# Depth of the shared scratch tag in the gated-recurrence pool, used by the head groups and the query/key normalisation

A Trainium2 kernel in Tile, reviewed for correctness before it was run.

## The reference

~~~python
import jax, jax.numpy as jnp
from jax import lax
import numpy as np
D_MODEL = 2048
BATCH = 1
SEQ = 256
DEPTH = 1
HG_HEADS = 8
HG_KDIM = 128
HG_VDIM = 128
HG_QF = HG_HEADS * HG_KDIM
HG_WIDTH = HG_HEADS * HG_VDIM
HG_CHUNK = 64
AT_HEADS = 16
AT_KV_HEADS = 2
AT_HEAD_DIM = 64
AT_GROUP = AT_HEADS // AT_KV_HEADS
AT_WIDTH = AT_HEADS * AT_HEAD_DIM
AT_KV_WIDTH = AT_KV_HEADS * AT_HEAD_DIM
WINDOW = 128
BLOCK = 128
D_FF = 4 * D_MODEL
EPS = 1e-6
SPLIT_SIZES = (HG_QF, HG_QF, HG_WIDTH, HG_WIDTH, AT_WIDTH, AT_KV_WIDTH, AT_KV_WIDTH, D_MODEL, D_MODEL)
D_IN = sum(SPLIT_SIZES)
kernel_name = "hybrid_hgrn2_swa_sink_gated"
def rmsnorm(x, g):
    xf = x.astype(jnp.float32)
    y = xf * lax.rsqrt(jnp.mean(xf * xf, axis=-1, keepdims=True) + EPS)
    return (y * g.astype(jnp.float32)).astype(x.dtype)
def alibi_slopes(n):
    return jnp.asarray(2.0 ** (-8.0 * (np.arange(n, dtype=np.float32) + 1.0) / n), dtype=jnp.float32)
def hgrn2(q, f_logit, i, lb):
    bsz, t_len, _ = q.shape
    n_chunks = t_len // HG_CHUNK
    c = HG_CHUNK
    lb = lb.astype(jnp.float32)
    qf = jax.nn.silu(q.astype(jnp.float32))
    fg = lb + (1.0 - lb) * jax.nn.sigmoid(f_logit.astype(jnp.float32))
    kf = 1.0 - fg
    logf = jnp.log(fg)
    def chunks(a, d):
        return a.reshape(bsz, n_chunks, c, HG_HEADS, d).transpose(0, 1, 3, 2, 4)
    q_c = chunks(qf, HG_KDIM)
    k_c = chunks(kf, HG_KDIM)
    g_c = chunks(logf, HG_KDIM)
    v_c = chunks(i.astype(jnp.float32), HG_VDIM)
    cum = jnp.cumsum(g_c, axis=3)
    ref = cum[:, :, :, c // 2 - 1:c // 2]
    a = jnp.einsum('bnhck,bnhsk->bnhcs', q_c * jnp.exp(cum - ref), k_c * jnp.exp(ref - cum))
    causal = jnp.tril(jnp.ones((c, c), dtype=bool))
    a = jnp.where(causal, a, 0.0)
    o_intra = jnp.einsum('bnhcs,bnhsv->bnhcv', a, v_c)
    last = cum[:, :, :, -1:]
    q_out = q_c * jnp.exp(cum)
    k_state = k_c * jnp.exp(last - cum)
    decay_last = jnp.exp(last[:, :, :, 0, :])
    def step(state, xs):
        qo, ks, vs, dl = xs
        o = jnp.einsum('bhck,bhkv->bhcv', qo, state)
        state = dl[..., None] * state + jnp.einsum('bhck,bhcv->bhkv', ks, vs)
        return state, o
    xs = (jnp.moveaxis(q_out, 1, 0), jnp.moveaxis(k_state, 1, 0),
          jnp.moveaxis(v_c, 1, 0), jnp.moveaxis(decay_last, 1, 0))
    s0 = jnp.zeros((bsz, HG_HEADS, HG_KDIM, HG_VDIM), jnp.float32)
    _, o_inter = lax.scan(step, s0, xs)
    o = o_intra + jnp.moveaxis(o_inter, 0, 1)
    return o.transpose(0, 1, 3, 2, 4).reshape(bsz, t_len, HG_HEADS, HG_VDIM)
def swa_sinks(q, k, v, sinks):
    bsz, t_len = q.shape[0], q.shape[1]
    nb = t_len // BLOCK
    qb = q.reshape(bsz, nb, BLOCK, AT_KV_HEADS, AT_GROUP, AT_HEAD_DIM)
    pad = jnp.zeros((bsz, BLOCK, AT_KV_HEADS, AT_HEAD_DIM), k.dtype)
    def band(a):
        ap = jnp.concatenate([pad, a], axis=1).reshape(bsz, nb + 1, BLOCK, AT_KV_HEADS, AT_HEAD_DIM)
        return jnp.concatenate([ap[:, :-1], ap[:, 1:]], axis=2)
    kb = band(k)
    vb = band(v)
    scale = AT_HEAD_DIM ** -0.5
    s = jnp.einsum('bnqhgd,bnkhd->bnhgqk', qb, kb).astype(jnp.float32) * scale
    qi = jnp.arange(BLOCK)[:, None]
    kj = jnp.arange(2 * BLOCK)[None, :]
    dist = qi + BLOCK - kj
    in_band = (dist >= 0) & (dist < WINDOW)
    blk = jnp.arange(nb)[:, None, None]
    valid = in_band[None] & ((blk > 0) | (kj[None] >= BLOCK))
    slopes = alibi_slopes(AT_HEADS)
    bias = -slopes[:, None, None] * dist.astype(jnp.float32)[None]
    s = s + bias.reshape(AT_KV_HEADS, AT_GROUP, BLOCK, 2 * BLOCK)[None, None]
    s = jnp.where(valid[None, :, None, None], s, -jnp.inf)
    sink = sinks.astype(jnp.float32).reshape(AT_KV_HEADS, AT_GROUP)[None, None, :, :, None, None]
    m = jnp.maximum(jnp.max(s, axis=-1, keepdims=True), sink)
    p = jnp.exp(s - m)
    p = p / (jnp.sum(p, axis=-1, keepdims=True) + jnp.exp(sink - m))
    o = jnp.einsum('bnhgqk,bnkhd->bnqhgd', p.astype(v.dtype), vb)
    return o.reshape(bsz, t_len, AT_WIDTH)
def setup_inputs(seed: int = 0) -> dict:
    key = jax.random.key(seed)
    ks = jax.random.split(key, 14)
    f32 = jnp.float32
    L = DEPTH
    return {
        "x": jax.random.normal(ks[0], (BATCH, SEQ, D_MODEL), f32),
        "norm_mix": 1.0 + 0.1 * jax.random.normal(ks[1], (L, D_MODEL), f32),
        "w_in": jax.random.normal(ks[2], (L, D_MODEL, D_IN), f32) * D_MODEL ** -0.5,
        "lb_logits": 0.5 * jax.random.normal(ks[3], (L, HG_QF), f32),
        "hg_norm": 1.0 + 0.1 * jax.random.normal(ks[4], (L, HG_VDIM), f32),
        "q_norm": 1.0 + 0.1 * jax.random.normal(ks[5], (L, AT_HEAD_DIM), f32),
        "k_norm": 1.0 + 0.1 * jax.random.normal(ks[6], (L, AT_HEAD_DIM), f32),
        "sinks": 0.5 * jax.random.normal(ks[7], (L, AT_HEADS), f32),
        "w_hg_out": jax.random.normal(ks[8], (L, HG_WIDTH, D_MODEL), f32) * HG_WIDTH ** -0.5,
        "w_at_out": jax.random.normal(ks[9], (L, AT_WIDTH, D_MODEL), f32) * AT_WIDTH ** -0.5,
        "w_out": jax.random.normal(ks[10], (L, D_MODEL, D_MODEL), f32) * D_MODEL ** -0.5,
        "norm_ffn": 1.0 + 0.1 * jax.random.normal(ks[11], (L, D_MODEL), f32),
        "w_up": jax.random.normal(ks[12], (L, D_MODEL, D_FF), f32) * D_MODEL ** -0.5,
        "w_down": jax.random.normal(ks[13], (L, D_FF, D_MODEL), f32) * (0.5 * D_FF ** -0.5),
    }
def reference(x, norm_mix, w_in, lb_logits, hg_norm, q_norm, k_norm, sinks,
              w_hg_out, w_at_out, w_out, norm_ffn, w_up, w_down):
    bsz, t_len, _ = x.shape
    lbp = jax.nn.softmax(lb_logits.astype(jnp.float32), axis=0)
    lower_bounds = jnp.cumsum(lbp, axis=0) - lbp[0:1]
    offsets = [int(v) for v in np.cumsum(SPLIT_SIZES)[:-1]]
    for l in range(DEPTH):
        h = rmsnorm(x, norm_mix[l])
        z = h @ w_in[l]
        hq, hf, hi, hgate, aq, ak, av, g_hg, g_at = jnp.split(z, offsets, axis=-1)
        o_hg = hgrn2(hq, hf, hi, lower_bounds[l]).astype(x.dtype)
        o_hg = rmsnorm(o_hg, hg_norm[l]) * jax.nn.silu(hgate.reshape(bsz, t_len, HG_HEADS, HG_VDIM))
        y_hg = o_hg.reshape(bsz, t_len, HG_WIDTH) @ w_hg_out[l]
        qa = rmsnorm(aq.reshape(bsz, t_len, AT_HEADS, AT_HEAD_DIM), q_norm[l])
        ka = rmsnorm(ak.reshape(bsz, t_len, AT_KV_HEADS, AT_HEAD_DIM), k_norm[l])
        va = av.reshape(bsz, t_len, AT_KV_HEADS, AT_HEAD_DIM)
        y_at = swa_sinks(qa, ka, va, sinks[l]) @ w_at_out[l]
        mixed = jax.nn.sigmoid(g_hg) * y_hg + jax.nn.sigmoid(g_at) * y_at
        x = x + mixed @ w_out[l]
        h2 = rmsnorm(x, norm_ffn[l])
        x = x + jnp.square(jax.nn.relu(h2 @ w_up[l])) @ w_down[l]
    return x
_drawn_inputs = setup_inputs
def setup_inputs(seed=0):
    import zlib
    import numpy as np
    out = dict(_drawn_inputs(seed))
    spreads = {}
    factors = {'q_norm': 3.847, 'k_norm': 3.766, 'sinks': 36.931}
    for name, (base, spread) in spreads.items():
        noise = np.random.default_rng([zlib.crc32(name.encode()), seed]).standard_normal(out[name].shape)
        drawn = base * np.exp(spread * noise) if base else spread * noise
        out[name] = __import__('jax').numpy.asarray(drawn.astype(out[name].dtype))
    for name, factor in factors.items():
        out[name] = (out[name] * factor).astype(out[name].dtype)
    return out
~~~

## The kernel before

This version deadlocked:

~~~text
DeadlockException: Deadlock detected!
Tile nq_q1_2444 (needed by I-2447, InstTensorTensor from kernel.py::545) is waiting for a slot of tag 'g2' of pool 'hg' (bufs=9); all of that tag's slots are held by d1_3_2375, d2_3_2376, en_3_2404, kf_3_2241, lf_3_2207, nh_q1_2445, nv_q0_2407, r_nq0_2439, t_nq0_2440.
Tile raw45_2623 (needed by I-2624, InstDMACopy from kernel.py::100) is waiting for a slot of tag 'raw' of pool 'raws' (bufs=4); all of that tag's slots are held by raw41_2344, raw42_2409, raw43_2485, raw44_2554.
Tile hi85_2556 (needed by I-2557, InstTensorCopy from kernel.py::105) is waiting for a slot of tag 'hi' of pool 'split' (bufs=4); all of that tag's slots are held by hi81_2411, hi82_2448, hi83_2487, hi84_2516.
If the tiles on a line above must be live at the same time, raise bufs= for their tag or give some of them another tag.
  line 979, in kernel: with tile.TileContext(nc) as tc:
~~~

Parts that the change does not touch are left out, as marked.

~~~python
import math
from contextlib import ExitStack
import numpy as np
import concourse.bass as bass
import concourse.tile as tile
from concourse import mybir
from concourse._compat import with_exitstack
F32 = mybir.dt.float32
F32R = mybir.dt.float32r
I32 = mybir.dt.int32
AF = mybir.ActivationFunctionType
ALU = mybir.AluOpType
AX = mybir.AxisListType
PSUM = bass.MemoryType.PSUM
P = 128
T = 256
D = 2048
KT = D // P
EPS = 1e-6
HG_HEADS = 8
AT_HEADS = 16
CHUNK = 64
D_FF = 8192
LN2 = math.log(2.0)
N_IN = 74
N_UP = D_FF // P
N_DOWN = D_FF // P
C_ID, C_DIST, C_MASK = 0, 128, 512
R_ONES, R_BLK = 0, 128
C_W = 640
R_W = 256
P_NM, P_NF, P_LB, P_HGN, P_QN, P_KN, P_SINK = 0, 16, 32, 40, 41, 42, 43
P_W = 59
# ... lines 34 to 48 left out
):
    nc = tc.nc
    ctx.enter_context(tc.manual_schedule())
    big = ctx.enter_context(tc.tile_pool(name="big", bufs=1))
    big.tile([P, 224], F32, name="pad0")
    raws = ctx.enter_context(tc.tile_pool(name="raws", bufs=4))
    split = ctx.enter_context(tc.tile_pool(name="split", bufs=3))
    ev = ctx.enter_context(tc.tile_pool(name="ev", bufs=2))
    base = ctx.enter_context(tc.tile_pool(name="base", bufs=1))
    psm = ctx.enter_context(tc.tile_pool(name="psm", bufs=4, space=PSUM))
    pss = ctx.enter_context(tc.tile_pool(name="pss", bufs=4, space=PSUM))
# ... lines 60 to 68 left out
    S_MIX = N_IN
    S_OUT = S_MIX + KT
    S_FF = S_OUT + KT
    S_END = len(chunks)
    AHEAD = 3
    N_START = 4
    T_START = 12
    START_LEAD = 4
    dg = base.tile([P, 2, 2, P], F32R, name="dg")
    cr = base.tile([P, R_W], F32R, name="cr")
    rstd = base.tile([P, T], F32, name="rstd")
    consts = base.tile([P, C_W], F32, name="consts")
    params = base.tile([P, 64], F32, name="params")[:, 0:P_W]
    lb = base.tile([P, HG_HEADS], F32, name="lb")
    omlb = base.tile([P, HG_HEADS], F32, name="omlb")
    kn8 = base.tile([P, 8], F32, name="kn8")[:, 0:1]
    r1 = base.tile([P, 8], F32, name="r1")[:, 0:2]
    sm = base.tile([P, 4, 2], F32, name="sm")
    base.tile([P, 24], F32, name="pad")
# ... lines 88 to 90 left out
    dist = consts[:, C_DIST : C_DIST + 384]
    mask = consts[:, C_MASK : C_MASK + P].bitcast(I32)
    hgn = params[:, P_HGN : P_HGN + 1]
    qng = params[:, P_QN : P_QN + 1]
    kng = params[:, P_KN : P_KN + 1]
    raw_of, hi_of, lo_of = {}, {}, {}
    def load(i):
        if i < S_END:
            raw_of[i] = raws.tile([P, KT, P], F32, tag="raw", name=f"raw{i}")
            nc.sync.dma_start(raw_of[i], chunks[i])
    def split_hi(h):
        i, q = divmod(h, 2)
        if N_START <= i < S_END:
            hi = hi_of[h] = split.tile([P, 8, P], F32R, tag="hi", bufs=4, name=f"hi{h}")
            nc.scalar.copy(hi, raw_of[i][:, 8 * q : 8 * q + 8, :])
    def split_lo(h):
        i, q = divmod(h, 2)
        if N_START <= i < S_END:
            lo = lo_of[h] = split.tile([P, 8, P], F32R, tag="lo", bufs=3, name=f"lo{h}")
# ... lines 110 to 140 left out
    def psum_main(i):
        return psm.tile([P, 2 * T], F32, tag="mm", name=f"mm{i}")
    def psum_side(n):
        return pss.tile([P, 512], F32, tag="sd", name=n)
    def total(ps, n):
        t = ev.tile([P, T], F32, tag="t", name=f"t{n}")
        s = ev.tile([P, T], F32, tag="s", bufs=3, name=f"s{n}")
        nc.scalar.copy(t, ps[:, T : 2 * T])
        nc.vector.tensor_add(s, ps[:, 0:T], t)
        return s
    def mean_eps(ps, n, v):
        nc.vector.tensor_scalar(v, ps, 1.0 / n, EPS, ALU.mult, ALU.add)
        return v
    def rsqrt_start(v, new, name):
        r, t = new(f"r_{name}"), new(f"t_{name}")
        nc.scalar.activation(r, v, AF.Ln)
        nc.scalar.activation(r, r, AF.Exp, scale=-0.5)
        nc.scalar.activation(t, r, AF.Square)
        return v, r, t
    def rsqrt_finish(v, r, t):
        nc.vector.scalar_tensor_tensor(t, t, -0.5, v, ALU.mult, ALU.mult)
        nc.vector.scalar_tensor_tensor(r, t, 1.5, r, ALU.add, ALU.mult)
        return r
    pools = {}
    def open_pool(name, bufs):
        st = ExitStack()
        pools[name] = (st, st.enter_context(tc.tile_pool(name=name, bufs=bufs)))
        return pools[name][1]
    def close_pool(name):
        pools.pop(name)[0].close()
    pe_side, post = {}, {}
    def at_pe(s, f):
        pe_side.setdefault(s, []).append(f)
    def at_post(s, f):
        post.setdefault(s, []).append(f)
    acts = {}
    def new_act(key, tag):
        acts[key] = big.tile([P, KT, 2, T], F32R, tag=tag, name=key)
        return acts[key]
    hT = new_act("hT", "A")
    xs = big.tile([P, KT, 2, T], F32, tag="C", name="xs")
    xv = xs[:, :, 0, :]
    xtok = xs[:, :, 1, :]
    nc.scalar.preload_act_table(AF.Exp)
    nc.scalar.dma_start(params, par)
    ap_pool = open_pool("aq", 1)
    aqz = ap_pool.tile([P, 8, T], F32, name="aqz")
    akz = ap_pool.tile([P, T], F32, name="akz")
    avz = ap_pool.tile([P, T], F32, name="avz")
    avt = ap_pool.tile([P, 2, P], F32, name="avt")
    start = open_pool("start", 6)
    cr0 = aqz[:, 0, :]
    raw0 = [start.tile([P, KT, P], F32, bufs=1, name=f"raw{i}") for i in range(N_START)]
    def load_x(lo, hi):
        nc.sync.dma_start(xv[:, lo:hi, :], x[:, lo:hi, :])
    def load_w(i, q):
        nc.sync.dma_start(raw0[i][:, 4 * q : 4 * q + 4, :], chunks[i][:, 4 * q : 4 * q + 4, :])
    load_x(0, 1)
    load_w(0, 0)
    load_x(1, 4)
    for i in range(1, N_START):
        load_w(i, 0)
    for q in range(1, 4):
        load_x(4 * q, 4 * q + 4)
        for i in range(N_START):
            load_w(i, q)
    load(N_START)
    load(N_START + 1)
    for t in range(2):
        nc.sync.dma_start(xtok[:, 8 * t : 8 * t + 8, :], x_tok[t].rearrange("p (m c) -> p m c", m=8))
    nc.sync.dma_start(cr0, csr)
    nc.sync.dma_start(consts, cst)
    load(N_START + 2)
    def x_part(lo, hi):
        for k in range(lo, hi):
            g = params[:, P_NM + k : P_NM + k + 1]
            nc.scalar.activation(hT[:, k, 0, :], xv[:, k, :], AF.Copy, scale=g)
            nc.vector.scalar_tensor_tensor(
                hT[:, k, 1, :], xv[:, k, :], g, hT[:, k, 0, :].bitcast(F32), ALU.mult, ALU.subtract
            )
    units = [(i, q) for q in range(4) for i in range(N_START)]
    start_w = {}
    def start_split(n):
        if n >= len(units):
            return
        i, q = units[n]
        if i == 0 and q > 0:
            x_part(4 * q, 4 * q + 4)
        src = raw0[i][:, 4 * q : 4 * q + 4, :]
        hi = start.tile([P, 4, P], F32R, tag="shi", name=f"shi{n}")
        lo = start.tile([P, 4, P], F32R, tag="slo", name=f"slo{n}")
        nc.scalar.copy(hi, src)
        nc.vector.tensor_sub(lo, src, hi.bitcast(F32))
        start_w[n] = hi, lo
    x_part(0, 1)
    start_split(0)
    x_part(1, 4)
    for n in range(1, START_LEAD):
        start_split(n)
    def constants():
        nc.vector.tensor_copy(cr, cr0)
        nc.vector.tensor_scalar(kn8, kng, 0.125, None, ALU.mult)
    def lower_bounds():
        logit = params[:, P_LB : P_LB + HG_HEADS]
        nc.vector.tensor_sub(lb, logit, logit)
        nc.scalar.activation(lb, lb, AF.Exp)
        nc.scalar.preload_act_table(AF.Sqrt)
        nc.vector.reciprocal(omlb, lb)
        nc.vector.tensor_mul(lb, lb, omlb)
        nc.vector.tensor_sub(lb, lb, lb)
        nc.vector.tensor_scalar(omlb, lb, -1.0, 1.0, ALU.mult, ALU.add)
    def sums(ps, lhsT, hi, lo):
        nc.tensor.matmul(ps, lhsT=lhsT, rhs=hi, start=True, stop=False)
        nc.tensor.matmul(ps, lhsT=lhsT, rhs=lo, start=False, stop=True)
    def norm_tok(total_sq, r):
        v, q = sm[:, 1, :], sm[:, 2, :]
        nc.vector.tensor_scalar(v, total_sq, 1.0 / D, EPS, ALU.mult, ALU.add)
        nc.scalar.activation(q, v, AF.Sqrt)
        nc.vector.reciprocal(r, q)
        nc.vector.tensor_mul(q, r, r)
        nc.vector.tensor_mul(q, q, v)
        nc.vector.tensor_scalar(q, q, -0.5, 1.5, ALU.mult, ALU.add)
        nc.vector.tensor_mul(r, r, q)
        for t in range(2):
            nc.scalar.activation(dg[:, 0, t, :], ident, AF.Copy, scale=r[:, t : t + 1])
            nc.vector.scalar_tensor_tensor(
                dg[:, 1, t, :], ident, r[:, t : t + 1], dg[:, 0, t, :].bitcast(F32), ALU.mult, ALU.subtract
            )
    norm_ps = {}
    def norm_pe(name):
        ps = norm_ps[name] = psum_side(f"rstd{name}")
        sums(ps[:, 0:T], ones, *(dg[:, a].rearrange("p t c -> p (t c)") for a in range(2)))
    def norm_post(name):
        nc.scalar.copy(rstd, norm_ps[name][:, 0:T])
    def squares(t):
        part = xtok[:, 8 * t : 8 * t + 8, :]
        nc.scalar.activation(part, part, AF.Square, accum_out=sm[:, 0, t : t + 1])
    at_post(7, lambda: squares(0))
    at_post(8, lambda: squares(1))
    at_post(8, lower_bounds)
    at_post(9, constants)
    at_post(9, lambda: norm_tok(sm[:, 0, :], r1))
    at_pe(10, lambda: norm_pe("1"))
    at_post(11, lambda: norm_post("1"))
    evac = {}
    def evac_z(ps, n, dst):
        s = total(ps, n)
        nc.gpsimd.tensor_mul(dst, s, rstd)
    hg = {}
    def to_hgrn():
        close_pool("start")
        hg["pool"] = hp = open_pool("hg", 1)
        hg["aT"] = [hp.tile([P, 4, P], F32, name=f"aT{i}") for i in range(2)]
        for t in hg["aT"]:
            nc.gpsimd.memset(t, 0.0)
    HG_AT = (0, 12, 18, 28)
    HG_LATE = (1, 0, 4, 0)
    S_V = (8, 24)
    vts = {}
    def evac_v(ps, n):
        v = vts[n] = hg["pool"].tile([P, 2, 512], F32, tag="vt", name=f"vt_{n}")
        for t in range(2):
            nc.scalar.activation(v[:, t, :], ps[t], AF.Copy, scale=r1[:, t : t + 1])
    for n in range(2):
        evac[S_V[n] + 3] = [(1, 0, lambda ps, i, n=n: evac_v(ps, n))]
    def group(g):
        b = HG_AT[g]
        H = (2 * g, 2 * g + 1)
        st = {}
        def g2(n):
            return hg["pool"].tile([P, 2, T], F32, tag="g2", bufs=9, name=f"{n}_{g}")
        def g2r(n):
            return hg["pool"].tile([P, 4, P], F32R, tag="g2", bufs=9, name=f"{n}_{g}")
        def zt():
            if "z" not in st:
                st["z"] = hg["pool"].tile([P, 6, T], F32, tag="z", bufs=2, name=f"z_{g}")
            return st["z"]
        def vtok(t, i):
            o = (2 * (g % 2) + i) * P
            return vts[g // 2][:, t, o : o + P]
        for j in range(6):
            evac[b + j] = [(1, 0, lambda ps, n, j=j: evac_z(ps, n, zt()[:, j, :]))]
        def post_sig():
            z = zt()
            sg = st["sg"] = hg["pool"].tile([P, 4, T], F32, tag="sg", name=f"sg_{g}")
            nc.scalar.activation(z[:, 0:2, :], z[:, 0:2, :], AF.Sigmoid)
            nc.scalar.activation(sg, z[:, 2:6, :], AF.Sigmoid)
        def post_fg():
            z = zt()
            for i, h in enumerate(H):
                nc.vector.tensor_scalar(
                    z[:, i, :], z[:, i, :], omlb[:, h : h + 1], lb[:, h : h + 1], ALU.mult, ALU.add
                )
            small = st["small"] = hg["pool"].tile([P, 2, T], I32, tag="g2", bufs=9, name=f"small_{g}")
            nc.vector.tensor_scalar(small, z[:, 0:2, :], 2.0**-60, None, ALU.is_lt)
        def post_ln():
            fg = zt()[:, 0:2, :]
            lf, lfb = g2("lf"), g2("lfb")
            nc.scalar.activation(lfb, fg, AF.Ln, scale=2.0**62)
            nc.scalar.activation(lf, fg, AF.Ln)
            nc.scalar.preload_act_table_set("natural_log_exp_and_others")
            st.update(lf=lf, lfb=lfb)
        def post_guard():
            z = zt()
            nc.gpsimd.tensor_scalar(st["lfb"], st["lfb"], -62.0 * LN2, None, ALU.add)
            kf = st["kf"] = g2("kf")
            nc.gpsimd.tensor_scalar(kf, z[:, 0:2, :], -1.0, 1.0, ALU.mult, ALU.add)
            nc.gpsimd.tensor_mul(z[:, 2:6, :], z[:, 2:6, :], st["sg"])
        def scan_view():
            return st["lf"].rearrange("p i (c a r) -> p (i c) a r", c=4, a=8)
        def post_pick():
            nc.vector.copy_predicated(st["lf"], st["small"], st["lfb"])
        def post_runs():
            v = scan_view()
            for r in range(1, 8):
                nc.vector.tensor_add(v[:, :, :, r], v[:, :, :, r], v[:, :, :, r - 1])
        def post_scan():
            v = scan_view()
            for a in range(1, 8):
                nc.vector.tensor_add(v[:, :, a, 7], v[:, :, a, 7], v[:, :, a - 1, 7])
            nc.vector.tensor_add(
                v[:, :, 1:8, 0:7], v[:, :, 1:8, 0:7], v[:, :, 0:7, 7:8].broadcast_to([P, 8, 7, 7])
            )
        def chunked(t):
            return t.rearrange("p i (c r) -> p (i c) r", c=4)
        def post_diff():
            c = chunked(st["lf"])
            d1, d2 = st["d1"], st["d2"] = g2("d1"), g2("d2")
            nc.vector.tensor_sub(chunked(d1), c, c[:, :, 31:32].broadcast_to([P, 8, CHUNK]))
            nc.gpsimd.tensor_sub(chunked(d2), c[:, :, 63:64].broadcast_to([P, 8, CHUNK]), c)
        def post_exp1():
            en = st["en"] = g2("en")
            nc.scalar.activation(en, st["d1"], AF.Exp, scale=-1.0)
            nc.scalar.activation(st["d1"], st["d1"], AF.Exp)
        def post_exp2():
            nc.scalar.activation(st["lf"], st["lf"], AF.Exp)
            nc.scalar.activation(st["d2"], st["d2"], AF.Exp)
        def post9():
            z, kf = zt(), st["kf"]
            q4 = z[:, 2:4, :].rearrange("p i (c r) -> p i c r", c=4)
            k4, grow, rest = (t.rearrange("p i (c r) -> p i c r", c=4) for t in (kf, st["lf"], st["d2"]))
            qq, kk, cross, carry = (g2(n) for n in ("qq", "kk", "cross", "carry"))
            x4 = cross.rearrange("p a (i t c) -> p a i t c", i=2, t=2)
            y4 = carry.rearrange("p a (i t c) -> p a i t c", i=2, t=2)
            nc.vector.tensor_mul(qq, z[:, 2:4, :], st["d1"])
            nc.vector.tensor_mul(kk, kf, st["en"])
            nc.gpsimd.tensor_mul(x4[:, 1], k4[:, :, 0::2, :], rest[:, :, 0::2, :])
            nc.gpsimd.tensor_mul(y4[:, 0, :, 1, :], k4[:, :, 1, :], rest[:, :, 1, :])
            nc.vector.tensor_mul(x4[:, 0], q4[:, :, 1::2, :], grow[:, :, 1::2, :])
            nc.gpsimd.tensor_mul(y4[:, 1, :, 0, :], q4[:, :, 2, :], grow[:, :, 2, :])
            wide = [P, 2, CHUNK]
            nc.gpsimd.tensor_mul(y4[:, 0, :, 0, :], x4[:, 1, :, 0, :], grow[:, :, 1, 63:64].broadcast_to(wide))
            nc.gpsimd.tensor_mul(y4[:, 1, :, 1, :], x4[:, 0, :, 1, :], grow[:, :, 2, 63:64].broadcast_to(wide))
            st.update(
                qq=qq,
                kk=kk,
                x4=x4,
                y4=carry.rearrange("p a (i c) -> p a i c", i=2),
            )
        def pe10():
            psk = psum_side(f"kst_{g}")
            psa = psum_side(f"a_{g}")
            x4, y4 = st["x4"], st["y4"]
            for t in range(2):
                for i in range(2):
                    o = (2 * t + i) * P
                    for r in range(2):
                        tok = slice(t * P + r * CHUNK, t * P + (r + 1) * CHUNK)
                        nc.tensor.matmul(
                            psa[r * CHUNK : (r + 1) * CHUNK, o + r * CHUNK : o + (r + 1) * CHUNK],
                            lhsT=st["kk"][:, i, tok],
                            rhs=st["qq"][:, i, tok],
                            start=True,
                            stop=True,
                        )
                    nc.tensor.matmul(
                        psa[0:CHUNK, o + CHUNK : o + P], lhsT=x4[:, 1, i, t, :], rhs=x4[:, 0, i, t, :], start=True, stop=True
                    )
            for i in range(2):
                nc.tensor.transpose(psk[:, i * P : (i + 1) * P], y4[:, 0, i, :], ident)
            st.update(psk=psk, psa=psa)
        def post10():
            aT = hg["aT"][g % 2]
            kst = st["kst"] = hg["pool"].tile([P, 2, P], F32, tag="kst", name=f"kst_{g}")
            nc.scalar.copy(kst, st["psk"][:, 0:T].rearrange("p (n c) -> p n c", n=2))
            psa = st["psa"].rearrange("p (n c) -> p n c", n=4)
            for r in range(2):
                rows, cols = slice(r * CHUNK, (r + 1) * CHUNK), slice(r * CHUNK, P)
                nc.vector.copy_predicated(
                    aT[rows, :, cols],
                    mask[rows, cols].unsqueeze(1).broadcast_to([CHUNK, 4, P - r * CHUNK]),
                    psa[rows, :, cols],
                )
            st["aT"] = aT
        def pe11():
            ps = st["psS"] = psum_side(f"kv_{g}")
            for i in range(2):
                nc.tensor.matmul(
                    ps[:, i * P : (i + 1) * P], lhsT=st["kst"][:, i, :], rhs=vtok(0, i), start=True, stop=True
                )
        def post11():
            S = st["S"] = hg["pool"].tile([P, 2, P], F32, tag="S", name=f"S_{g}")
            nc.scalar.copy(S, st["psS"][:, 0:T].rearrange("p (n c) -> p n c", n=2))
        def pe12():
            ps = psum_side(f"o_{g}")
            for i in range(2):
                for t in range(2):
                    o = i * T + t * P
                    nc.tensor.matmul(
                        ps[:, o : o + P],
                        lhsT=vtok(t, i),
                        rhs=st["aT"][:, 2 * t + i, :],
                        start=True,
                        stop=t == 0,
                    )
                nc.tensor.matmul(ps[:, o : o + P], lhsT=st["S"][:, i, :], rhs=st["y4"][:, 1, i, :], start=False, stop=True)
            st["pso"] = ps
        def post12():
            o = st["o"] = hg["pool"].tile([P, 2, T], F32, tag="o", name=f"o_{g}")
            sq = st["sq"] = g2("osq")
            hi = st["sqh"] = g2r("osqh")
            ps = st["pso"].rearrange("p (i t) -> p i t", i=2)
            nc.scalar.activation(hi.rearrange("p n c -> p (n c)"), st["pso"], AF.Square)
            nc.vector.tensor_copy(o, ps)
            nc.gpsimd.tensor_mul(sq, o, o)
            nc.gpsimd.tensor_mul(o, o, zt()[:, 4:6, :])
        def post12b():
            lo = st["sql"] = g2r("osql")
            flat = "p i t -> p (i t)"
            nc.vector.tensor_sub(
                lo.rearrange("p n c -> p (n c)"),
                st["sq"].rearrange(flat),
                st["sqh"].rearrange("p n c -> p (n c)").bitcast(F32),
            )
        def pe13():
            ps = psum_side(f"oms_{g}")
            sums(ps, ones, *(st[n].rearrange("p n c -> p (n c)") for n in ("sqh", "sql")))
            st["psn"] = ps
        def post13():
            st["v"] = mean_eps(st["psn"].rearrange("p (i t) -> p i t", i=2), P, g2("ov"))
        def post13b():
            st["r"] = rsqrt_start(st["v"], g2, f"o{g}")
        def post14():
            o = st["o"]
            r = rsqrt_finish(*st["r"])
            nc.vector.scalar_tensor_tensor(o, o, hgn, r, ALU.mult, ALU.mult)
        def post15():
            split_act(acts["oact"][:, 2 * g : 2 * g + 2], st["o"])
        for kind, off, f in (
            (at_post, 13, post_sig),
            (at_post, 14, post_fg),
            (at_post, 15, post_ln),
            (at_post, 16, post_guard),
            (at_post, 17, post_pick),
            (at_post, 18, post_runs),
            (at_post, 19, post_scan),
            (at_post, 20, post_diff),
            (at_post, 21, post_exp1),
            (at_post, 22, post_exp2),
            (at_post, 23, post9),
            (at_pe, 25, pe10),
            (at_post, 26, post10),
            (at_pe, 27, pe11),
            (at_post, 28, post11),
            (at_pe, 29, pe12),
            (at_post, 30, post12),
            (at_post, 31, post12b),
            (at_pe, 32, pe13),
            (at_post, 33, post13),
            (at_post, 34, post13b),
            (at_post, 36, post14),
            (at_post, 37, post15),
        ):
            kind(2 * b + off + HG_LATE[g], f)
    for g in range(4):
        group(g)
    gp = {}
    def to_gates():
        close_pool("hg")
        gp["gates"] = open_pool("gates", 1)
        gp["g"] = gp["gates"].tile([P, 2, 2 * D], F32, name="gates_t")
        gp["at"] = open_pool("at", 2)
        gp["kd"] = gp["at"].tile([P, 2, 2, T], F32R, bufs=1, name="kd")
    S_AK, S_AV, S_AQ, S_G = 6, 7, 34, 42
    T_GATES = 91
    evac[S_AK] = [(1, 0, lambda ps, n: evac_z(ps, n, akz))]
    evac[S_AV] = [(1, 0, lambda ps, n: evac_z(ps, n, avz))]
    for j in range(8):
        evac[S_AQ + j] = [(1, 0, lambda ps, n, j=j: evac_z(ps, n, aqz[:, j, :]))]
    def avpe():
        gp["avps"] = psum_side("avps")
        for t in range(2):
            nc.tensor.transpose(gp["avps"][:, t * P : (t + 1) * P], avz[:, t * P : (t + 1) * P], ident)
    def avpost():
        nc.scalar.copy(avt, gp["avps"][:, 0:T].rearrange("p (t d) -> p t d", t=2))
    at_pe(2 * S_AV + 4, avpe)
    at_post(2 * S_AV + 5, avpost)
    def qknorm(s, z, gain, n, name, late=0):
        st = {}
        def new(m, dt=F32):
            return hg["pool"].tile([P, 512], dt, tag="g2", bufs=9, name=m)[:, 0:n]
        def a():
            sq, hi = st["sq"], st["hi"] = new(f"nq_{name}"), new(f"nh_{name}", F32R)
            nc.scalar.activation(hi, z, AF.Square)
            nc.gpsimd.tensor_mul(sq, z, z)
        def a2():
            st["lo"] = new(f"nl_{name}", F32R)
            nc.vector.tensor_sub(st["lo"], st["sq"], st["hi"].bitcast(F32))
        def b():
            st["ps"] = psum_side(f"nps_{name}")
            sums(st["ps"][:, 0:n], blk64, st["hi"], st["lo"])
        def c():
            st["v"] = mean_eps(st["ps"][:, 0:n], 64, new(f"nv_{name}"))
        def c2():
            st["r"] = rsqrt_start(st["v"], new, f"n{name}")
        def d():
            r = rsqrt_finish(*st["r"])
            nc.vector.scalar_tensor_tensor(z, z, gain, r, ALU.mult, ALU.mult)
        at_post(s, a)
        at_post(s + 1, a2)
        at_pe(s + 2 + late, b)
        at_post(s + 3 + late, c)
        at_post(s + 4 + late, c2)
        at_post(s + 5 + late, d)
    halves = (slice(0, 64), slice(64, P))
    def stack_k():
        kd = gp["kd"]
        for n, own in enumerate(halves):
            for r in halves:
                nc.scalar.copy(kd[r, n, 0, :], akz[own, :])
        for n, own in enumerate(halves):
            for r in halves:
                nc.vector.tensor_sub(kd[r, n, 1, :], akz[own, :], kd[own, n, 0, :].bitcast(F32))
    qs = {}
    def stack_q(j):
        t = qs[j] = gp["at"].tile([P, 2, T], F32R, tag="qs", bufs=3, name=f"qs_{j}")
        for n, own in enumerate(halves):
            nc.scalar.copy(t[own, n, :], aqz[own, j, :])
        for n, own in enumerate(halves):
            nc.vector.tensor_sub(t[halves[1 - n], n, :], aqz[own, j, :], t[own, n, :].bitcast(F32))
    qknorm(30, akz, kn8, T, "k")
    at_post(T_GATES, stack_k)
    for j, t in enumerate((74, 78, 82, 85)):
        qknorm(t, aqz[:, 2 * j : 2 * j + 2, :].rearrange("p j t -> p (j t)"), qng, 512, f"q{j}")
    def pair(j, s):
        st = {}
        heads = (j, j + 8)
        def pool():
            return gp["at"]
        def a():
            st["ps"] = []
            for n in range(2):
                ps = psum_side(f"s_{j}_{n}")
                kd = gp["kd"]
                for m in range(2):
                    nc.tensor.matmul(
                        ps[:, P : P + T], lhsT=qs[j][:, n, P:T], rhs=kd[:, n, m, :], start=m == 0, stop=m == 1
                    )
                for m in range(2):
                    nc.tensor.matmul(
                        ps[:, 0:P], lhsT=qs[j][:, n, 0:P], rhs=kd[:, n, m, 0:P], start=m == 0, stop=m == 1
                    )
                st["ps"].append(ps)
        def a2():
            sc = pool().tile([P, 2, 384], F32, tag="sc", name=f"sc_{j}")
            mx = pool().tile([P, 2, 16], F32, tag="mx", name=f"mx_{j}")[:, :, 0:2]
            for n, h in enumerate(heads):
                nc.vector.scalar_tensor_tensor(
                    sc[:, n, :],
                    dist,
                    float(np.float32(2.0 ** (-8.0 * (h + 1.0) / AT_HEADS))),
                    st["ps"][n][:, 0:384],
                    ALU.mult,
                    ALU.add,
                )
            nc.vector.tensor_reduce(mx[:, :, 0:1], sc[:, :, 0:P], AX.X, ALU.max)
            nc.vector.tensor_reduce(mx[:, :, 1:2], sc[:, :, P:384], AX.X, ALU.max)
            for n, h in enumerate(heads):
                nc.vector.tensor_scalar(
                    mx[:, n, :], mx[:, n, :], params[:, P_SINK + h : P_SINK + h + 1], -1.0, ALU.max, ALU.mult
                )
            st.update(sc=sc, mx=mx)
        def b():
            sc, mx = st["sc"], st["mx"]
            sm = pool().tile([P, 2, 16], F32, tag="sm", name=f"sm_{j}")[:, :, 0:2]
            es = pool().tile([P, 2, 16], F32, tag="es", name=f"es_{j}")[:, :, 0:2]
            for n, h in enumerate(heads):
                for q, sl in enumerate((slice(0, P), slice(P, 384))):
                    nc.scalar.activation(
                        sc[:, n, sl], sc[:, n, sl], AF.Exp, bias=mx[:, n, q : q + 1], accum_out=sm[:, n, q : q + 1]
                    )
                nc.scalar.activation(es[:, n, :], mx[:, n, :], AF.Exp, bias=params[:, P_SINK + h : P_SINK + h + 1])
            st.update(sm=sm, es=es)
        def b2():
            sc, sm = st["sc"], st["sm"]
            nc.vector.tensor_add(sm, sm, st["es"])
            nc.vector.reciprocal(sm, sm)
            for n in range(2):
                nc.gpsimd.tensor_scalar(sc[:, n, 0:P], sc[:, n, 0:P], sm[:, n, 0:1], None, ALU.mult)
                nc.scalar.activation(sc[:, n, P:384], sc[:, n, P:384], AF.Copy, scale=sm[:, n, 1:2])
        def c():
            st["pt"] = []
            for n in range(2):
                ps = psum_side(f"pt_{j}_{n}")
                for m in range(3):
                    nc.tensor.transpose(
                        ps[:, m * P : (m + 1) * P], st["sc"][:, n, m * P : (m + 1) * P], ident
                    )
                st["pt"].append(ps)
        def c2():
            pT = pool().tile([P, 2, 384], F32, tag="pT", bufs=1, name=f"pT_{j}")
            nc.scalar.copy(pT[:, 0, :], st["pt"][0][:, 0:384])
            nc.vector.tensor_copy(pT[:, 1, :], st["pt"][1][:, 0:384])
            st["pT"] = pT
        def d():
            ps = psum_side(f"po_{j}")
            for n in range(2):
                r = slice(64 * n, 64 * n + 64)
                nc.tensor.matmul(ps[r, 0:T], lhsT=avt[:, 0, r], rhs=st["pT"][:, n, 0:T], start=True, stop=False)
            for n in range(2):
                r = slice(64 * n, 64 * n + 64)
                nc.tensor.matmul(ps[r, P:T], lhsT=avt[:, 1, r], rhs=st["pT"][:, n, T:384], start=False, stop=True)
            st["po"] = ps
        def d2():
            split_act(acts["oact"][:, 8 + j], st["po"][:, 0:T])
        at_post(s - 1, lambda: stack_q(j))
        at_pe(s, a)
        at_post(s + 1, a2)
        at_post(s + 2, b)
        at_post(s + 3, b2)
        at_pe(s + 5, c)
        at_post(s + 6, c2)
        at_pe(s + 8, d)
        at_post(s + 9, d2)
    for j in range(8):
        pair(j, 93 + 6 * j)
    T_SIG = 2 * S_G + 55
    def evac_gate(ps, n):
        for t in range(2):
            dst = gp["g"][:, t, 512 * n : 512 * n + 512]
            nc.scalar.activation(dst, ps[t], AF.Sigmoid if n >= 6 else AF.Copy, scale=r1[:, t : t + 1])
    def sig_gate(n):
        for t in range(2):
            v = gp["g"][:, t, 512 * n : 512 * n + 512]
            nc.scalar.activation(v, v, AF.Sigmoid)
    for n in range(8):
        evac[S_G + 4 * n + 3] = [(1, 0, lambda ps, i, n=n: evac_gate(ps, n))]
    for n in range(6):
        at_post(T_SIG + n, lambda n=n: sig_gate(n))
    def open_mix():
        close_pool("at")
        gp["mx"] = open_pool("mx", 2)
    at_post(2 * S_MIX - 1, open_mix)
    mixing = {}
    def mix_tok(ps, n, b):
        y = mixing[n, b] = gp["mx"].tile([P, 2, 512], F32, tag=f"y{b}", name=f"y{b}_{n}")
        for t in range(2):
            cols = slice(D * b + 512 * n, D * b + 512 * n + 512)
            nc.vector.tensor_mul(y[:, t, :], gp["g"][:, t, cols], ps[t])
        if b:
            nc.gpsimd.tensor_add(mixing[n, 0], mixing[n, 0], y)
# ... lines 702 to 721 left out
    def open_ff():
# ... lines 723 to 726 left out
        gp["x2"] = p.tile([P, 2, D], F32, name="x2")
        acts["h2"] = p.tile([P, KT, 2, T], F32R, name="h2")
        gp["sq"] = p.tile([P, 512], F32, name="sqt")
        gp["ss"] = p.tile([P, 2, 4], F32, name="ss")
        gp["r2"] = p.tile([P, 2], F32, name="r2")
# ... lines 732 to 778 left out
    def evac_up(k):
# ... lines 780 to 783 left out
        def q(ps, n):
            nc.scalar.activation(box["s"], box["s"], AF.Square)
            split_act(acts[f"u{k // 16}"][:, k % 16], box["s"], nc.gpsimd.tensor_copy)
        return [(1, 0, f), (1, 1, q)]
    def evac_down(n, half):
        def f(ps, i):
            add_tok(ps, n)
            if half == 1:
                for t in range(2):
                    cols = slice(512 * n, 512 * n + 512)
                    nc.sync.dma_start(out[t, :, cols], gp["x2"][:, t, cols])
        return [(1, 0, f)]
    jobs = []
    for i in range(S_G):
# ... lines 798 to 892 left out
_PROGRAM_INPUTS = ("xT", "x_tok", "par", "cst", "csr", "w_in_t", "w_mix_t", "w_out_t", "w_up_t", "w_down_t")
def _constants():
# ... lines 895 to 908 left out
    r[:, R_BLK : R_BLK + P] = same
    return c, r
def _tiles(w):
    k, f = w.shape
    return np.ascontiguousarray(w.reshape(k // P, P, f // P, P).transpose(2, 1, 0, 3))
def _rows(w):
    k, f = w.shape
    w = w.reshape(k // (4 * P), 4, P, f // 512, 512).transpose(3, 0, 2, 1, 4)
    return np.ascontiguousarray(w).reshape(-1, P, KT, P)
def _layout(inputs):
    g = {n: np.asarray(v) for n, v in inputs.items()}
# ... lines 920 to 926 left out
    par[:, P_QN] = np.tile(g["q_norm"].reshape(64), 2)
    par[:, P_KN] = np.tile(g["k_norm"].reshape(64), 2)
# ... lines 929 to 934 left out
    def heads(gr):
        return _tiles(w_in[:, np.concatenate([np.arange(o + 256 * gr, o + 256 * gr + 256) for o in (o_f, o_q, o_g)])])
    def values(n):
        return _rows(w_in[:, o_i + 512 * n : o_i + 512 * n + 512])
    w_in_t = np.concatenate(
        [
# ... lines 941 to 955 left out
    cst, csr = _constants()
    return {
        "xT": xT,
        "x_tok": np.ascontiguousarray(x.reshape(2, P, D)),
# ... lines 960 to 968 left out
def kernel(**inputs):
# ... lines 970 to 973 left out
    args = [
        nc.dram_tensor(n, arrays[n].shape, mybir.dt.from_np(arrays[n].dtype), kind="ExternalInput").ap()
        for n in _PROGRAM_INPUTS
    ]
    out = nc.dram_tensor("out", (2, P, D), F32, kind="ExternalOutput").ap()
    with tile.TileContext(nc) as tc:
        trunk_kernel(tc, *args, out)
    r = _run(nc, [arrays], core_ids=[0])
    return np.ascontiguousarray(r.results[0]["out"]).reshape(1, T, D)
~~~

## The change

The head groups of the recurrence and the attention query/key normalisations draw their [128, 512] fp32 scratch tiles from one tag, `g2`, of pool `hg`. In the software-pipelined schedule, the last head group overlaps the first query normalisations, so more of these tiles are live together than nine slots can hold. The change gives the tag thirteen slots at every call that names it. Schedule, arithmetic and all other pools stay as they were.

~~~diff
--- before.py
+++ after.py
@@ -307,11 +307,11 @@
         b = HG_AT[g]
         H = (2 * g, 2 * g + 1)
         st = {}
         def g2(n):
-            return hg["pool"].tile([P, 2, T], F32, tag="g2", bufs=9, name=f"{n}_{g}")
+            return hg["pool"].tile([P, 2, T], F32, tag="g2", bufs=13, name=f"{n}_{g}")
         def g2r(n):
-            return hg["pool"].tile([P, 4, P], F32R, tag="g2", bufs=9, name=f"{n}_{g}")
+            return hg["pool"].tile([P, 4, P], F32R, tag="g2", bufs=13, name=f"{n}_{g}")
         def zt():
             if "z" not in st:
                 st["z"] = hg["pool"].tile([P, 6, T], F32, tag="z", bufs=2, name=f"z_{g}")
             return st["z"]
@@ -330,9 +330,9 @@
             for i, h in enumerate(H):
                 nc.vector.tensor_scalar(
                     z[:, i, :], z[:, i, :], omlb[:, h : h + 1], lb[:, h : h + 1], ALU.mult, ALU.add
                 )
-            small = st["small"] = hg["pool"].tile([P, 2, T], I32, tag="g2", bufs=9, name=f"small_{g}")
+            small = st["small"] = hg["pool"].tile([P, 2, T], I32, tag="g2", bufs=13, name=f"small_{g}")
             nc.vector.tensor_scalar(small, z[:, 0:2, :], 2.0**-60, None, ALU.is_lt)
         def post_ln():
             fg = zt()[:, 0:2, :]
             lf, lfb = g2("lf"), g2("lfb")
@@ -537,9 +537,9 @@
     at_post(2 * S_AV + 5, avpost)
     def qknorm(s, z, gain, n, name, late=0):
         st = {}
         def new(m, dt=F32):
-            return hg["pool"].tile([P, 512], dt, tag="g2", bufs=9, name=m)[:, 0:n]
+            return hg["pool"].tile([P, 512], dt, tag="g2", bufs=13, name=m)[:, 0:n]
         def a():
             sq, hi = st["sq"], st["hi"] = new(f"nq_{name}"), new(f"nh_{name}", F32R)
             nc.scalar.activation(hi, z, AF.Square)
             nc.gpsimd.tensor_mul(sq, z, z)
~~~

## The check

The check is the build for the chip, then a run in the instruction-level simulator with its race detector on. The run must end, and the outputs must be finite and agree with the reference within bounds. The ways it can end:

A. it passes
B. a data race: two accesses to the same memory (SBUF, PSUM or DRAM) that nothing orders, a PSUM bank conflict among them
C. a semaphore race: a wait that different increments can meet, or an increment or clear that is not ordered with a wait and can change what the wait sees
D. deadlock or hang: instructions wait on each other for ever, whether the build finds the cycle, the simulator stops, or the run times out
E. NaN or inf turns up in an output or on the way
F. wrong values: finite, but they differ from the reference by more than the check allows
G. a read of memory that was never written or still holds another tile's data, or an access out of bounds
H. the build refuses the kernel: no space, an operand or instruction that the hardware rules do not allow, or a check of the builder such as low-precision accumulation
I. the chip stops the program with an error

## The review, before the run

**Slots of `g2`, the reported cycle.** Group 3 has `b=28` and `HG_LATE[3]=0`, so its steps are 56+off. `post_diff` is at 76, `post_exp1` at 77, `post_exp2` at 78 and `post9` at 79. The query norms start at 74, 78, 82 and 85.
- When `a()` of q1 runs at step 78, lf, kf, d1, d2 and en of group 3 are live, with nv, r and t of q0 and nh_q1. That is nine, exactly the list in the report; `nq_q1` is the tenth.
- At step 79 `post9` adds four. qq makes 11, and kk makes 12 even if d1 is not yet back. cross makes 13 with nothing returned.
- carry would be the fourteenth, but d1 and en are last read by `tensor_mul(qq, …, st["d1"])` and `tensor_mul(kk, kf, st["en"])`. Both stand earlier in the vector queue and need nothing from carry, so carry can only wait, not lock.
- `d()` of q0 then frees three, and lf, kf and d2 go at the end of `post9`.

**Later steps of the same tag.** Step 81 has at most qq, kk, cross, carry, nh_q1, nl_q1 and nv_q1, which is 7. Step 82 has carry, nv_q1, r and t of q1, nh_q2 and nq_q2, which is 6. Step 86 has osq, osqh, three tiles of q2 and three of q3, which is 8. Nothing comes near 13. Steps before 78 already scheduled with nine slots.

**The other two waiting tiles.** `hi85` needs hi81, whose matmuls sit on PE behind `b()` of q1. That needs nl_q1 and so nq_q1. `raw45` waits further down the same jam. Both fit as consequences of the `g2` stall.

**Space.** `hg` without `g2` is aT 4, vt 4, z 12, sg 4, kst 1, S 1 and o 2 KiB, or 28 KiB. Thirteen slots of 2 KiB bring it to 54 KiB, from 46. `start`, which stood in the same place above `aq`, needs 32+12+12 = 56 KiB, so the new pool is smaller than one that already fitted. The visible total is about 202 KiB, against the roughly 208 KiB usable that the Trainium skill's SBUF page gives. All four `g2` requests carry `bufs=13`; none still says 9.

**Least trusted place: `hg` to `gates`.** `stack_k` at `T_GATES = 91` needs `kd`, so `to_gates` has closed `hg` by then. Yet group 3 runs `post14` at 92 and `post15` at 93, reading ov_3, r, t and o_3.
- If `kd` had to wait for one of those tiles, its scalar copies would wait on vector work at 92. That work stands behind `stack_k`'s own vector subtractions, which is a cycle.
- All `hg` allocations end at step 90, so 91 looks chosen for this, and tracing the old version past this point raised nothing.
- In allocation order, o_3 would lie at 52–54 KiB, beyond `gates` plus `at` (about 52 KiB). The `g2` slots under `kd` matter. The main loop is not shown, so this is not closed.

**PSUM.** Side banks number four. The peak is pt of pair j with s of pair j+1 (steps 98 and 99), exactly four, released by `c2` and `a2`. In `pe12` each `start=True` follows a finished group, so the bank-wide clear described on the skill's PSUM page destroys nothing needed. The two halves in `d()` lie in different quadrants.

**Attention pool.** qs, sc and mx recur every six steps and die within five. pT with one slot is written at 99+6j and last read at 101+6j. These are safe.

**Ordering.** Tile derives the semaphores from tile accesses. A deeper tag adds no unsynchronised access.

**Reads, shapes and numerics.** aT is zeroed once, and the predicated copies touch only written parts of `psa`. The views and arithmetic are unchanged. Lower bounds reduce to 0 for one layer, and the `is_lt 2**-60` branch guards the logarithm. These values come from a version that never ran, so a small doubt stays.

Chances: A 0.61, B 0.03, C 0.01, D 0.21, E 0.01, F 0.05, G 0.03, H 0.04, I 0.01.

Forecast: A.

## The result

The version deadlocked.

~~~text
DeadlockException: Deadlock detected!
Tile raw51_2951 (needed by I-2952, InstDMACopy from kernel.py::100) is waiting for a slot of tag 'raw' of pool 'raws' (bufs=4); all of that tag's slots are held by raw47_2738, raw48_2784, raw49_2843, raw50_2901.
If the tiles on a line above must be live at the same time, raise bufs= for their tag or give some of them another tag.
  line 979, in kernel: with tile.TileContext(nc) as tc:
~~~

## The repair

A later version passed the same check. Against the failing version:

~~~diff
--- before.py
+++ after.py
@@ -516,19 +516,19 @@
         group(g)
     gp = {}
     def to_gates():
         close_pool("hg")
         gp["gates"] = open_pool("gates", 1)
         gp["g"] = gp["gates"].tile([P, 2, 2 * D], F32, name="gates_t")
         gp["at"] = open_pool("at", 2)
         gp["kd"] = gp["at"].tile([P, 2, 2, T], F32R, bufs=1, name="kd")
     S_AK, S_AV, S_AQ, S_G = 6, 7, 34, 42
-    T_GATES = 91
+    T_GATES = 93
     evac[S_AK] = [(1, 0, lambda ps, n: evac_z(ps, n, akz))]
     evac[S_AV] = [(1, 0, lambda ps, n: evac_z(ps, n, avz))]
     for j in range(8):
         evac[S_AQ + j] = [(1, 0, lambda ps, n, j=j: evac_z(ps, n, aqz[:, j, :]))]
     def avpe():
         gp["avps"] = psum_side("avps")
         for t in range(2):
             nc.tensor.transpose(gp["avps"][:, t * P : (t + 1) * P], avz[:, t * P : (t + 1) * P], ident)
     def avpost():
@@ -667,19 +667,19 @@
         at_pe(s, a)
         at_post(s + 1, a2)
         at_post(s + 2, b)
         at_post(s + 3, b2)
         at_pe(s + 5, c)
         at_post(s + 6, c2)
         at_pe(s + 8, d)
         at_post(s + 9, d2)
     for j in range(8):
-        pair(j, 93 + 6 * j)
+        pair(j, 95 + 6 * j)
     T_SIG = 2 * S_G + 55
     def evac_gate(ps, n):
         for t in range(2):
             dst = gp["g"][:, t, 512 * n : 512 * n + 512]
             nc.scalar.activation(dst, ps[t], AF.Sigmoid if n >= 6 else AF.Copy, scale=r1[:, t : t + 1])
     def sig_gate(n):
         for t in range(2):
             v = gp["g"][:, t, 512 * n : 512 * n + 512]
             nc.scalar.activation(v, v, AF.Sigmoid)
~~~

## Which parts matter

Each of these was run through the same check:

- only the part of the repair at lines 676 to 676 (from `pair(j, 93 + 6 * j)`) of the failing version: deadlocked, as before

## Why

**The fault.** `T_GATES = 91` puts `at_post(T_GATES, stack_k)` at step 91, while group 3 still uses `hg` tiles after that. Group 3 has `b = 28` and `HG_LATE` 0, so `kind(2 * b + off + HG_LATE[g], f)` puts `post14` at 92 and `post15` at 93. `post14` reads `ov`, `r` and `t` (tag `g2`) and `o_3`. `post15` reads `o_3`. `stack_k` writes `kd`, which belongs to pool `at`. `to_gates` opens that pool only after `close_pool("hg")`, in the space that `hg` leaves.

**The cycle, in code order.**
1. Step 91, scalar: `nc.scalar.copy(kd[r, n, 0, :], akz[own, :])`.
2. Step 91, vector: `nc.vector.tensor_sub(kd[r, n, 1, :], ...)`, which reads the first half of `kd`.
3. Step 92, vector: `post14`, the last reader of `ov`, `r` and `t`.
4. Step 93: `post15`, the last reader of `o_3`.

The waiter is 1: on this reading its bytes must first be given up by `hg` tiles whose last readers are at 3 or 4. The holder, 3, stands behind 2 in the vector queue, and 2 waits for 1. The kernel enters `tc.manual_schedule()`, so this order is taken as fixed.

**How the message arises.** The only line names `raw51`, which is a consequence.
- In the first report `raw42_2409` and `hi81_2411` follow `nv_q0_2407` (step 77). `hi82_2448` follows `nh_q1_2445` (step 78). So the high split of half h stands after the posts of step h−4, and chunk i is loaded after those of step 2i−7.
- If that cadence holds, `raw51` is requested after the posts of step 95 and needs the slot of `raw47`, whose halves are 94 and 95.
- The high split of half 95 is a scalar copy after the posts of step 91, behind `stack_k`'s scalar copies. With scalar stopped there, `raw47` is never released.
- No `hi` or `g2` tile is listed, which fits a wait on space from a closed pool and not on a full tag.

**The change itself.** The `g2` line is gone from the report, and the repair keeps `bufs=13`. Thirteen slots removed the first stall and let the build reach the next one. The order 91, 92, 93 was already in the older version.

**The repair.** `T_GATES = 93` is the part that the cure cannot do without. `group(g)` registers its posts before `at_post(T_GATES, stack_k)`, so at step 93 `post15` comes first. If the call of `to_gates` moves with the constant, every `hg` user then precedes the first write of `kd`, which waits only on earlier work. This reorders real work and silences nothing.

`pair(j, 95 + 6 * j)` alone was run and deadlocked, so it does not break the cycle. It looks like a companion: with 93, `stack_q(0)` would use `gp["at"]` at step 92 and pair 0's scores would read `kd` on PE at step 93, ahead of or level with `stack_k`. `T_GATES = 93` alone was not run.

**Not settled.** The lines that call `to_gates` are left out, as is the step at which `evac_gate` first runs. Nothing shown tells which `g2` slots the late tiles of group 3 held, or whether `kd` waits for overlapping tiles only or for the whole old pool. Pools `gates` and `at` together could contain a second wait of the same kind. Whether `T_GATES = 93` would pass with nine `g2` slots was not run; the first stall, at step 78, comes before it.

## On a chip

The build stops, so no program reaches a chip. Were the same waits issued, scalar and vector would wait on each other for ever, which the Trainium skill's page on debugging hangs describes as an unsatisfiable set of semaphore waits; were the wait dropped, `kd` could overwrite scratch that `post14` still reads. This rests on that page and on the order in the code; nothing was run on a chip.

## The review in hindsight

The review named the cause and chose another letter. Under "Least trusted place" it wrote that `kd`'s scalar copies "would wait on vector work at 92" and that this work "stands behind `stack_k`'s own vector subtractions, which is a cycle". That is the cycle described under Why.

The step that went wrong was the excuse: "All `hg` allocations end at step 90, so 91 looks chosen for this, and tracing the old version past this point raised nothing." The end of allocation was taken as if it were the end of use. A closed pool's bytes become free after the last access, and the review had itself placed such accesses at 92 and 93. That the old version traced cleanly proved nothing either, since its report was a scheduling deadlock whose first stall is at step 78.

The layout figures could have raised the doubt instead of easing it. In a layout by order of allocation that agrees with the review's place for `o_3`, `g2` spans about 20 to 46 KiB and `kd` about 32 to 36 KiB, so two `g2` slots lie under `kd`. No line showed that the late tiles avoided them. An open cycle with visible step numbers 91, 92 and 93 deserved more than 0.21.

The count for `g2` was right: thirteen slots did clear the reported stall.

## What to carry to other kernels

When a pool is closed and another is opened in its space, compare the first write into the new pool with the last access to every old tile, not with the last allocation. Under `tc.manual_schedule()`, if that access stands later in code on an engine whose earlier work needs the new tile, it is a cycle wherever the new tile must wait for the old one's space. A deadlock report may name only a load that starved downstream, so look for the engine whose next work would have released the holder. When a change clears one reported stall, trace on past that point, because the earlier version never got there.
